# A change to a kernel

A Trainium2 kernel in raw Bass. Each change is traced through the code before it is run; then its result is given, and at the end why.

## The inputs

From the reference program:

~~~python
D_MODEL = 1024
BATCH = 1
SEQ = 128
DEPTH = 2
DEC_BATCH = 1
DEC_SEQ = 512
PAST_LEN = 128
GRID_W = 64
EPS = 1e-6
HG_HEADS = 8
HG_DK = 64
HG_DV = 64
HG_CHUNK = 32
FORGET_FLOOR = 1e-6
MLA_HEADS = 8
MLA_Q_LORA = 384
MLA_KV_LORA = 256
MLA_NOPE = 64
MLA_ROPE = 32
MLA_V = 64
MLA_SCALE = (MLA_NOPE + MLA_ROPE) ** -0.5
ROPE_AXIS_DIM = MLA_ROPE // 2
ROPE_BASE = 10000.0
Q_BLOCK = 128
MIX_WIDTH = HG_HEADS * HG_DV + MLA_HEADS * MLA_V
IN_WIDTHS = (HG_HEADS * HG_DK, HG_HEADS * HG_DK, HG_HEADS * HG_DK, HG_HEADS * HG_DV, HG_HEADS * HG_DV, MLA_Q_LORA, MLA_KV_LORA, MLA_ROPE)
IN_WIDTH = 3 * HG_HEADS * HG_DK + 2 * HG_HEADS * HG_DV + MLA_Q_LORA + MLA_KV_LORA + MLA_ROPE
PEER_HEADS = 8
PEER_NKEYS = 128
PEER_EXPERTS = PEER_NKEYS * PEER_NKEYS
PEER_DQ = 256
PEER_TOPK = 16
TOK_BLOCK = 128
kernel_name = 'hymba_hgrn2_mla_peer_diffusion_step'
~~~

The reference program's inputs, by name, type and shape:

~~~text
x_prompt: float32 [1, 128, 1024]
x_sample: float32 [1, 512, 1024]
cache_ckv: float32 [1, 2, 128, 256]
cache_kpe: float32 [1, 2, 128, 32]
state_hgrn: float32 [1, 2, 2, 8, 64, 64]
c: float32 [1, 1024]
c_ctx: float32 [1024]
w_ada: float32 [2, 1024, 6144]
b_ada: float32 [2, 6144]
norm_mix: float32 [2, 1024]
w_in: float32 [2, 1024, 3232]
hgrn_lb_logits: float32 [2, 2, 512]
hgrn_norm: float32 [2, 64]
mla_q_norm: float32 [2, 384]
mla_wqb: float32 [2, 384, 768]
mla_kv_norm: float32 [2, 256]
mla_wkvb: float32 [2, 256, 1024]
w_out: float32 [2, 1024, 1024]
norm_ffn: float32 [2, 1024]
peer_wq: float32 [2, 1024, 2048]
peer_keys: float32 [2, 2, 8, 128, 128]
peer_u: float32 [2, 16384, 1024]
peer_v: float32 [2, 16384, 1024]
final_norm: float32 [1024]
~~~

## The kernel

This version passes the check below. Parts that the changes do not touch are left out, as marked.

~~~python
from contextlib import ExitStack
import numpy as np
import concourse.bass as bass
from concourse import mybir
ALU = mybir.AluOpType
ACT = mybir.ActivationFunctionType
AX = mybir.AxisListType
F32 = mybir.dt.float32
I32 = mybir.dt.int32
U32 = mybir.dt.uint32
U8 = mybir.dt.uint8
P = 128
D = 1024
KC = D // P
DEPTH = 2
EPS = 1e-6
FLOOR = 1e-6
SEQ, DEC, PAST = 128, 512, 128
TILES = (SEQ // P, DEC // P)
PASSES = [(g, l) for l in range(DEPTH) for g in range(2)]
NT = [TILES[g] for g, _ in PASSES]
U0 = [sum(NT[:p]) for p in range(4)]
NU = sum(NT)
H, DK = 8, 64
QL, KVL, ROPE, DQ = 384, 256, 32, 96
SCALE = float(64 + 32) ** -0.5
NK, TOPK = 128, 16
EXPERTS = NK * NK
N_IN, N_OUT, N_WQ = 26, 8, 16
N_ADA, SECT = 48, 8
WR = 3
GR = 10
CU = 2
CV = 2
WG = 16
NG = P // WG
WCH = 2
NCU = H * TOPK // CU
NCV = H * TOPK // CV
LEVELS = (1, 2, 4, 8, 16, 32, 64)
MERGED = 5
LV = len(LEVELS) + 2
BATCHES = [[(0, 1)], [(0, 4)], [(0, 1)], [(0, 3), (3, 4)]]
def masks():
# ... lines 45 to 47 left out
    for i, c in enumerate(LEVELS[:MERGED]):
        out[(i + 1) // 3, (i + 1) % 3] = (s // (2 * c) == t // (2 * c)) & (s // c % 2 != t // c % 2)
    return out
def modulations(l, lo, hi):
    out = []
    for j in range(lo, hi):
        out.append((("ada", l, j), 1.5))
# ... lines 55 to 81 stand in the diff
    return [(("topk", u, hh), 7.5) for hh in range(H)] + [(("soft", u), 2)]
def spread(a, b):
    def placed(steps):
        total, at, out = sum(us for _, us in steps), 0.0, []
        for step, us in steps:
# ... lines 87 to 125 stand in the diff
        pieces = int(a[1] % SECT > 0) + int(a[1] % SECT == SECT - 1)
        return {"it": 1 + pieces, "ia": 1, "id": pieces}
    if name == "adafin":
        return {"mods": 1}
    if name == "norm":
        n = 4 if a[2] else 2
        return {"ms": 1, "rt": 1, "xn": 1, "tp": n, "te": n}
    if name == "inp":
        return {"it": 1, "ia": 1}
# ... lines 135 to 148 stand in the diff
        p = a[0]
        n = 2 * NT[p] + PASSES[p][0]
        return {"tp": n, "te": n}
    if name in ("kn", "va"):
        n = H if name == "kn" else NT[a[0]] + PASSES[a[0]][0]
# ... lines 154 to 187 left out
    for step in PLAN + [("end",)]:
# ... lines 189 to 193 left out
PLACE = {step: k for k, step in enumerate(PLAN)}
def before(k, name):
    return TALLY[k].get(name, 0)
def after(step, name):
    return TALLY[PLACE[step] + 1].get(name, 0)
def weight_tiles():
    out = []
    for k, step in enumerate(PLAN):
        name, a = step[0], step[1:]
        it, wu = before(k, "it"), before(k, "wu")
        if name == "ada":
            srcs = [("w_ada", (a[0], a[1]))]
        elif name == "inp":
            p, _, j = a
# ... lines 208 to 221 left out
    for k, step in enumerate(PLAN):
        if step[0] in ("u", "v"):
# ... lines 224 to 228 left out
WEIGHTS = weight_tiles()
GATHERS = gathers()
# ... lines 231 to 233 left out
def build(nc, A, O):
    with ExitStack() as ctx:
# ... lines 236 to 243 left out
        hT = sb("hT", [P, KC, DEC])
        hflat = hT[:, :, :].rearrange("p a b -> p (a b)")
        cqT = hT[:, 0:3, :]
        ckvT = hflat[:, 1536:2816].rearrange("p (a b) -> p a b", a=2)
        mT = hflat[:, 3072:4096].rearrange("p (c t) -> p c t", t=P)
        wring = sb("wring", [P, WR, KC, P])
        wqb = sb("wqb", [P, 3, H * DQ])
        wkvb = sb("wkvb", [P, 2, H * P])
        keysT = wkvb[:, :, :].rearrange("p c (s k) -> p (c s) k", k=NK)
# ... lines 253 to 255 left out
        wqbf = wqb[:, :, :].rearrange("p a b -> p (a b)")
        QP = wqbf[:, 0:1024].rearrange("p (b g t) -> p b g t", b=2, t=P)
        KX = wqbf[:, 1024:2048].rearrange("p (b g t) -> p b g t", b=2, t=P)
# ... lines 259 to 264 stand in the diff
        V = sb("V", [P, 4, 512])
        att = V
        GT = sb("GT", [P, 4, 512])
# ... lines 268 to 273 left out
        ckv = lat[:, 1536:2816].rearrange("p (t n) -> p t n", n=KVL)
        kpe = lat[:, 2816:2976].rearrange("p (t n) -> p t n", n=ROPE)
# ... lines 276 to 280 left out
        rt = xn[:, 0:512].rearrange("p (i n) -> p i n", i=4)
        KTn = xn[:, :].rearrange("p (d g t) -> p d g t", d=2, t=P)
        ring = sb("ring", [P, GR, D])
# ... lines 284 to 286 left out
        S = sb("S", [P, 2, 4, DK])
# ... lines 288 to 295 left out
        part = hflat[:, 2816:3072].rearrange("p (b n) -> p b n", b=2)
        bada = sb("bada", [P, DEPTH, N_ADA])
        nrm = sb("nrm", [P, DEPTH, 2, KC])
        mods = sb("mods", [P, DEPTH, N_ADA, 2])
        Am = sb("Am", [P, DEPTH, 2, KC, 2])
# ... lines 301 to 308 stand in the diff
        st = sb("st", [P, 4])
        sty = sb("sty", [P, 4])
# ... lines 311 to 334 left out
        pp = ps("pp", [P, 2, 1024])
# ... lines 336 to 338 left out
        s_row = sem("s_row")
# ... lines 340 to 344 left out
        s_keys = sem("s_keys")
        s_Sst = sem("s_Sst")
        s_out = sem("s_out")
# ... lines 348 to 351 left out
        C = {name: sem("s_" + name) for name in (
            "it",
            "ia",
            "id",
            "tp",
            "te",
# ... lines 358 to 395 left out
        def both(a, b):
# ... lines 397 to 399 left out
        def state_in(t, d, nt):
            first = t == 0 if d == 0 else t == nt - 1
# ... lines 402 to 405 left out
        def _(sp):
            for dst, src in consts:
                sp.dma_start(dst, src).then_inc(s_const, 16)
            n = 0
            for k, step in enumerate(PLAN):
                name, a = step[0], step[1:]
                while n < len(WEIGHTS) and WEIGHTS[n][3] == k:
                    array, index, _, _ = WEIGHTS[n]
                    if n >= WR:
                        which, value = WEIGHTS[n - WR][2]
                        sp.wait_ge(C[which], value)
                    src = A[array]
                    for i in index:
                        src = src[i]
                    dst = wring[:, n % WR, :, 0:src.shape[2]] if src.shape[2] < P else wring[:, n % WR]
                    sp.dma_start(dst, src).then_inc(s_w[n % WR], 16)
                    n += 1
# ... lines 423 to 455 stand in the diff
                        sp.wait_ge(C["it"], after(("sc", 3, NT[3] - 1, H - 1), "it"))
                        sp.wait_ge(C["td"], before(len(PLAN), "td"))
                        sp.dma_start(frow, A["frow"]).then_inc(s_frow, 16)
                    sp.wait_ge(C["y"], i + 1)
                    sp.dma_start(O["y"][i], yt[:, i % 2, :]).then_inc(s_yst[i % 2], 16)
            sp.wait_ge(s_out, 16 * 4)
            sp.wait_ge(s_Sst, 16 * 2)
            sp.wait_ge(s_yst[0], 16 * 3)
            sp.wait_ge(s_yst[1], 16 * 2)
        @block.gpsimd
        def _(pool):
            pool.iota(iota16[:, :], [[1, TOPK]], base=0, channel_multiplier=0,
                      allow_small_or_imprecise_dtypes=True).then_inc(s_const, 16)
            for n, (u, col, table, _) in enumerate(GATHERS):
                if table == "peer_u":
                    rows = eidx[:, u % 3, col:col + 1]
                    if col % TOPK == 0:
                        pool.wait_ge(C["eh"], H * u + col // TOPK + 1)
                else:
                    rows = eidxT[:, u % 3, token(col):token(col) + 1]
                    if col == 0:
                        pool.wait_ge(C["te"], after(("soft", u), "te"))
                if n >= GR:
                    which, value = GATHERS[n - GR][3]
                    pool.wait_ge(C[which], value)
# ... lines 481 to 488 left out
        def _(pe):
# ... lines 490 to 505 left out
            def transposes(pieces, signal=True):
# ... lines 507 to 514 left out
                ins.then_inc(C["tp"], 1)
                return n % 2
            def copied():
                pe.wait_ge(C["te"], freed["te"])
            def gate_row(which, g, l):
                b = pair("ia")
                pe.wait_ge(C["id"], after(("ada", l, (3 * which + 3) * SECT - 1), "id"))
# ... lines 522 to 526 left out
            def norm(k, p, t, which):
# ... lines 528 to 530 left out
                if which:
                    copied()
                    for i in range(2):
                        transposes([mT[:, 4 * i + c, :] for c in range(4)])
            def project(k, p, b, j):
                t0, t1 = BATCHES[p][b]
                if j == 0:
# ... lines 538 to 553 stand in the diff
                lv = before(PLACE["hg", p, t, 0], "lv")
# ... lines 555 to 561 stand in the diff
                            for e, r in enumerate(rows):
                                ins = nc.tensor.matmul(out[:, e * 512 + gg * P:e * 512 + (gg + 1) * P], Kt[r, d, gg, :],
                                                       sigq[r, gg, cols], start=(d == 0), stop=(d == 1))
                    ins.then_inc(C["it"], 1)
                    return
                if m < LV - 1:
                    out = pair("id" if m <= MERGED else "ia")
                    pe.wait_ge(C["lv"], lv + m)
# ... lines 570 to 576 left out
                pe.wait_ge(C["id"], after(("hg", p, t, MERGED), "id"))
                pe.wait_ge(C["ia"], after(("hg", p, t, LV - 2), "ia"))
# ... lines 579 to 583 left out
                pe.wait_ge(C["lv"], lv + LV - 1)
# ... lines 585 to 587 left out
                for d in range(2):
                    for gg in range(4):
                        for e in range(2):
                            hh = 2 * gg + e
                            at = 512 + 256 * d + gg * DK
                            ins = nc.tensor.matmul(out[64 * e:64 * e + 64, at:at + DK], KTn[:, d, gg, 64 * e:64 * e + 64],
# ... lines 594 to 601 stand in the diff
                for hh in range(H):
                    gg, e = hh // 2, hh % 2
                    r = slice(64 * e, 64 * e + 64)
                    for d in range(2):
                        ins = nc.tensor.matmul(out[:, 512 * e + gg * DK:512 * e + (gg + 1) * DK],
                                               sigq[r, 4 + 4 * d + gg, t * P:(t + 1) * P],
                                               state_in(t, d, NT[p])[r, gg, :], start=(d == 0), stop=(d == 1))
                ins.then_inc(C["it"], 1)
            def latents_T(k, p):
                g = PASSES[p][0]
                pe.wait_ge(C["cn"], before(k, "cn"))
# ... lines 613 to 618 left out
            def keys_T(k, p):
                keys = (NT[p] + PASSES[p][0]) * P
                pe.wait_ge(s_wb, 32 * (p + 1))
                for hh in range(H):
                    b = pair("ia")
                    for k0 in range(0, keys, 512):
                        kn = min(512, keys - k0)
# ... lines 626 to 638 left out
            def queries(k, p, t):
                b = pair("ia")
                for half in range(2):
                    for c in range(3):
                        ins = nc.tensor.matmul(b[:, half * 512:half * 512 + QL], cqT[:, c, t * P:(t + 1) * P],
                                               wqb[:, c, half * QL:(half + 1) * QL], start=(c == 0), stop=(c == 2))
                ins.then_inc(C["it"], 1)
                pe.wait_ge(C["ia"], freed["ia"])
                if PASSES[p][0]:
                    pe.wait_ge(C["qr"], before(k, "qr") + 1)
                for i in range(2):
                    transposes([qn[:, (4 * i + c) * DQ:(4 * i + c + 1) * DQ] for c in range(4)])
                copied()
            def scores(k, p, t, hh):
                keys = (NT[p] + PASSES[p][0]) * P
                b = pair("ia")
                for k0 in range(0, keys, 512):
                    kn = min(512, keys - k0)
# ... lines 657 to 659 left out
            def head(k, p, t, hh):
                kt_n = NT[p] + PASSES[p][0]
                hi = hh % 2
# ... lines 663 to 673 left out
            def project_chunk(i, by, product):
# ... lines 675 to 677 left out
                for j in range(i * WCH, (i + 1) * WCH):
                    wt = wtile()
# ... lines 680 to 682 left out
            def output(k, p, t, i):
                if i == 0:
                    g, l = PASSES[p]
                    gate_row(0, g, l)
                    pe.wait_ge(C["hg"], before(k, "hg"))
# ... lines 688 to 691 left out
                project_chunk(i, "id", lambda out, w, m, c: nc.tensor.matmul(
                    out, m, w, start=(c == 0), stop=(c == KC - 1)))
            def peer_queries(k, p, t, i):
                if i == 0:
                    copied()
                project_chunk(i, "ia", lambda out, w, m, c: nc.tensor.matmul(
# ... lines 698 to 704 stand in the diff
                        ins = nc.tensor.matmul(b[:, a * P:(a + 1) * P], qpT[:, 8 * i + a, :], keysT[:, 8 * i + a, :],
                                               start=True, stop=True)
                    ins.then_inc(C["it"], 1)
            def modulation(k, l, j):
                def columns(i):
                    b = pair("id")
                    ins = nc.tensor.matmul(b[:, 0:2], part[:, i % 2, :], pick2[:, :], start=True, stop=True)
                    ins.then_inc(C["it"], 1)
                wt = wtile()
# ... lines 714 to 726 left out
            def sum_v(k, u, c):
# ... lines 728 to 732 left out
                rows = [landed(pe, "peer_v", u, col) for col in cols]
# ... lines 734 to 748 left out
            def finish(k, u):
                p = max(q for q in range(4) if U0[q] <= u)
                gate_row(1, *PASSES[p])
# ... lines 752 to 758 stand in the diff
                if step[0] in do:
                    do[step[0]](k, *step[1:])
        @block.scalar
        def _(act):
            def got_t(n):
                act.wait_ge(C["tp"], n + 1)
# ... lines 765 to 770 left out
            def root(k, dst, src):
                act.wait_ge(C["ms"], before(k, "ms") + 1)
                nc.scalar.activation(dst, src, ACT.Sqrt).then_inc(C["rt"], 1)
            def norm(k, p, t, which):
                g, l = PASSES[p]
                if t == 0:
                    act.wait_ge(C["mods"], after(("adafin", l, which), "mods"))
                root(k, st[:, 2:3], st[:, 1:2])
                n = before(k, "tp")
                for i in range(2):
# ... lines 781 to 787 stand in the diff
                if which:
                    u = U0[p] + t
                    if u >= 2:
                        act.wait_ge(C["gu"], H * TOPK * (u - 1))
                    for i in range(2):
                        src = got_t(n + 2 + i)
                        copy(h2[:, u % 2, 512 * i:512 * (i + 1)].rearrange("p (c t) -> p c t", t=P), src)\
                            .then_inc(C["te"], 1)
            def project(k, p, b, j):
                g = PASSES[p][0]
                t0, t1 = BATCHES[p][b]
                nt, w = t1 - t0, (t1 - t0) * P
# ... lines 800 to 819 left out
            def start_tile(k, p, t):
                cols = slice(t * P, (t + 1) * P)
                act.wait_ge(C["fg"], before(k, "fg"))
                act.wait_ge(C["lv"], before(k, "lv"))
# ... lines 824 to 827 left out
                    copy(Pt[:, 1 - d], f[d])
                ins = nc.scalar.activation(Xt[:, :, :, :].rearrange("p d g t -> p (d g) t"), sigq[:, 4:12, cols],
# ... lines 830 to 839 stand in the diff
                        copy(KTn[:, d], got_t(n + d)).then_inc(C["te"], 1)
                    src = got_pair(before(k, "it"))
                    copy(o[:, t, :], src[:, 0:512])
                    copy(Uc[:, :, t, :], src[:, 512:1024].rearrange("p (d n) -> p d n", d=2)).then_inc(C["ia"], 1)
                elif m > MERGED:
                    c = LEVELS[m - 1]
                    src = got_pair(before(k, "it")).rearrange("p (a t) -> p a t", t=P)
                    act.wait_ge(C["id"], after(("hg", p, t, MERGED), "id"))
# ... lines 848 to 851 left out
            def latents(k, p):
                root(k, st8[:, 2, :], st8[:, 1, :])
            def out_norm(k, p, t):
                root(k, st8[:, 2, :], st8[:, 1, :])
            def latents_T(k, p):
                n = before(k, "tp")
                if not PASSES[p][0]:
                    act.wait_ge(s_Sst, 16 * (PASSES[p][1] + 1))
                for t in range(NT[p]):
                    copy(cqT[:, :, t * P:(t + 1) * P], got_t(n)[:, 0:3, :]).then_inc(C["te"], 1)
                    n += 1
                for t in range(NT[p] + PASSES[p][0]):
# ... lines 864 to 866 left out
                    copy(kT[64:96, :, t * P:(t + 1) * P],
                         src[0:ROPE, 2:3, :].to_broadcast([ROPE, H, P])).then_inc(C["te"], 1)
            def keys_T(k, p):
                keys = (NT[p] + PASSES[p][0]) * P
                for hh in range(H):
                    copy(kT[0:64, hh, 0:keys], got_pair(before(k, "it") + hh)[0:64, 0:keys]).then_inc(C["ia"], 1)
            def values(k, p):
                for t in range(NT[p] + PASSES[p][0]):
# ... lines 875 to 880 stand in the diff
                    copy(QT[0:DQ, 4 * i:4 * i + 4, :], got_t(before(k, "tp") + i)[0:DQ, :, :]).then_inc(C["te"], 1)
            def scores(k, p, t, hh):
                keys = (NT[p] + PASSES[p][0]) * P
                b = got_pair(before(k, "it"))
                if hh == 0:
                    act.wait_ge(s_out, 32 * (PASSES[p][1] + 1))
# ... lines 887 to 892 left out
            def head(k, p, t, hh):
# ... lines 894 to 896 left out
                copy(PT[:, hh % 2, 0:a, :], got_t(n)[:, 0:a, :]).then_inc(C["te"], 1)
                if kt_n > 4:
                    copy(PT[:, hh % 2, 4, :], got_t(n + 1)[:, 0, :]).then_inc(C["te"], 1)
            def output(k, p, t, step):
                if step:
                    return
# ... lines 903 to 908 stand in the diff
                    return
                i = step * WCH // 8
# ... lines 911 to 916 left out
            def soft(k, u):
# ... lines 918 to 920 left out
                if u >= 3:
                    act.wait_ge(C["gv"], H * TOPK * (u - 2))
                copy(eidxT[:, u % 3, :], src[:, 0, :]).then_inc(C["te"], 1)
            def gelu(k, u):
                act.wait_ge(C["dot"], u + 1)
                nc.scalar.activation(gl[:, :], dot[:, :], ACT.Gelu).then_inc(C["gl"], 1)
                copy(wvT[:, :], got_t(before(k, "tp"))[:, 0, :]).then_inc(C["te"], 1)
                act.wait_ge(C["te"], before(k, "te") + 1)
                for group in range(2):
                    place(u, group)
            def place(u, group):
# ... lines 932 to 935 left out
                dst = wz[:, at:at + 32 * WG].rearrange("p (i q z) -> p i q z", q=4, z=32)[:, :, :, 0]
# ... lines 937 to 955 left out
            do = {"ada": modulation, "norm": norm, "inp": project, "hg": recurrence, "hgfin": out_norm,
# ... lines 957 to 964 left out
        def _(dve):
# ... lines 966 to 972 left out
            def rms(k, src, junk, s, n):
                link(v.tensor_tensor_reduce(junk, src, src, 1.0, 0.0, ALU.mult, ALU.add, s[:, 0:1]))
                v.tensor_scalar(s[:, 1:2], s[:, 0:1], 1.0 / n, EPS, ALU.mult, ALU.add).then_inc(C["ms"], 1)
                dve.wait_ge(C["rt"], before(k, "rt") + 1)
                link(v.reciprocal(s[:, 3:4], s[:, 2:3]))
            def norm(k, p, t, which):
# ... lines 979 to 984 stand in the diff
                g, l = PASSES[p]
                t0, t1 = BATCHES[p][b]
                dve.wait_ge(C["ia"], before(k, "ia"))
                for d in range(2):
                    for a in range(4):
                        f = sigq[:, 4 + 4 * d + a, t0 * P:t1 * P]
# ... lines 991 to 994 left out
            def recurrence(k, p, t, step):
                first = PLACE["hg", p, t, 0]
                lv, it = before(first, "lv"), before(k, "it")
                cols = slice(t * P, (t + 1) * P)
                qt = sigq[:, 0:4, cols]
                def double(c):
                    pb, pf, xb, xf = halves(Pt, 0, c), halves(Pt, 1, c), halves(Xt, 0, c), halves(Xt, 1, c)
                    m = 4 * P // (2 * c)
                    dst = both(xb[:, :, 1, :], xf[:, :, 0, :])
                    end = both(pb[:, :, 0, 0:1], pf[:, :, 1, c - 1:c])
                    link(v.tensor_tensor(dst, dst, end.to_broadcast([P, 2, m, c]), ALU.mult))
                    dst = both(pb[:, :, 0, :], pf[:, :, 1, :])
                    end = both(pb[:, :, 1, 0:1], pf[:, :, 0, c - 1:c])
                    link(v.tensor_tensor(dst, dst, end.to_broadcast([P, 2, m, c]), ALU.mult))
                def operands(m):
                    c = LEVELS[m - 1]
                    if m >= 3:
                        dve.wait_ge(C["it"], after(("hg", p, t, m - 2), "it"))
# ... lines 1013 to 1021 left out
                    v.tensor_tensor(qb[:, :, :, 1, :], pf[:, :, :, 1, :], q[:, :, :, 1, :], ALU.mult).then_inc(C["lv"], 1)
                def through():
                    dve.wait_ge(C["it"], after(("hg", p, t, LV - 3), "it"))
# ... lines 1025 to 1029 left out
                    v.tensor_tensor(QP[:, 0], Xt[:, 0], Kt[:, 1], ALU.mult).then_inc(C["lv"], 1)
                def merge(m):
# ... lines 1032 to 1039 left out
                        ins = v.copy_predicated(Asb[:, :, :], where, src)
                    ins.then_inc(C["id"], 1)
                    dve.wait_ge(C["id"], before(k, "id") + 1)
# ... lines 1043 to 1049 stand in the diff
                    operands(step + 1)
                else:
                    through()
                if step <= MERGED:
                    merge(step)
            def states(k, p):
                nt = NT[p]
                dve.wait_ge(s_sw, 16 * n_small(p))
                dve.wait_ge(C["ia"], after(("hg", p, nt - 1, LV - 1), "ia"))
                tmp = xn[:, 0:512].rearrange("p (d g n) -> p d g n", d=2, n=DK)
                for i in range(nt - 1):
                    tb_ = nt - 1 - i
                    old = S[:, :, :, :] if i == 0 else both(state_in(i, 0, nt), state_in(tb_, 1, nt))
                    new = both(Uc[:, 0, i], Uc[:, 1, tb_]).rearrange("p d (g n) -> p d g n", n=DK)
                    decay = both(Dt[:, 0, i], Dt[:, 1, tb_]).unsqueeze(3).to_broadcast([P, 2, 4, DK])
                    link(v.tensor_tensor(tmp, old, decay, ALU.mult))
                    ins = v.tensor_tensor(new, tmp, new, ALU.add)
                    if i + 1 < nt - 1:
# ... lines 1068 to 1086 stand in the diff
                link(v.tensor_reduce(st8[:, 0, :], sq, AX.X, ALU.add))
                v.tensor_scalar(st8[:, 1, :], st8[:, 0, :], 1.0 / DK, EPS, ALU.mult, ALU.add).then_inc(C["ms"], 1)
                dve.wait_ge(C["rt"], before(k, "rt") + 1)
                link(v.reciprocal(st8[:, 3, :], st8[:, 2, :]))
                link(v.tensor_tensor(ov, ov, st8[:, 3, :].unsqueeze(2).to_broadcast([P, H, DK]), ALU.mult))
                link(v.tensor_tensor(ov, ov, hrow[:, l, :].unsqueeze(1).to_broadcast([P, H, DK]), ALU.mult))
                v.tensor_tensor(o[:, t, :], o[:, t, :], GT[:, t, :], ALU.mult).then_inc(C["hg"], 1)
# ... lines 1094 to 1102 left out
            def latents(k, p):
                g, nt = PASSES[p][0], NT[p]
                dve.wait_ge(s_sw, 16 * n_small(p))
                dve.wait_ge(s_row, 32 * (p + 1))
# ... lines 1107 to 1130 left out
            def queries(k, p, t):
                if not PASSES[p][0]:
                    return
                dve.wait_ge(C["tp"], before(k, "tp"))
                dve.wait_ge(C["ia"], before(k, "ia") + 1)
                qv = qn.rearrange("p (h n) -> p h n", n=DQ)
                for ax in range(2):
                    vec = qv[:, :, 64 + 16 * ax:80 + 16 * ax].rearrange("p h (two n) -> p h two n", two=2)
                    cs = [rope[:, i, t, 8 * ax:8 * ax + 8].unsqueeze(1).to_broadcast([P, H, 8]) for i in range(2)]
                    ins = rotate(vec, 8, cs[0], cs[1])
                    if ax == 0:
                        link(ins)
                ins.then_inc(C["qr"], 1)
            def scores(k, p, t, hh):
                keys = (NT[p] + PASSES[p][0]) * P
# ... lines 1146 to 1166 left out
                v.tensor_tensor(x[:, g + t, :], x[:, g + t, :], xn[:, :], ALU.add).then_inc(C["id"], 1)
# ... lines 1168 to 1216 left out
            def dots(k, u, c):
# ... lines 1218 to 1220 left out
                for i in range(CU):
                    rows = landed(dve, "peer_u", u, c * CU + i)
# ... lines 1223 to 1251 left out
            def modulation(k, l, j):
                n, done = before(k, "it") + 1, before(k, "id")
                cols = ([j - 1] if j % SECT else []) + ([j] if j % SECT == SECT - 1 else [])
                for i, col in enumerate(cols):
                    dve.wait_ge(C["it"], n + i + 1)
                    v.tensor_tensor(mods[:, l, col, :], pp[:, (n + i) % 2, 0:2],
                                    bada[:, l, col:col + 1].to_broadcast([P, 2]), ALU.add).then_inc(C["id"], 1)
            def modulation_end(k, l, which):
                dve.wait_ge(C["id"], before(k, "id"))
# ... lines 1261 to 1279 left out
            link(v.tensor_tensor(lt[:, 3], lt[:, 0], lt[:, 1], ALU.add))
            link(v.reciprocal(lt[:, 3], lt[:, 3]))
            link(v.tensor_tensor(lt[:, 0], lt[:, 0], lt[:, 3], ALU.mult))
            link(v.tensor_tensor(lt[:, 1], lt[:, 1], lt[:, 3], ALU.mult))
            link(v.tensor_tensor(lb[:, :, 0, :], lt[:, 0], lt[:, 0], ALU.subtract))
# ... lines 1285 to 1291 stand in the diff
                if step[0] in do:
                    do[step[0]](k, *step[1:])
def kernel(**inputs):
# ... lines 1295 to 1299 left out
    def rows(a):
# ... lines 1301 to 1338 left out
    A = {k: nc.dram_tensor(f"in_{k}", v.shape, mybir.dt.from_np(v.dtype), kind="ExternalInput").ap()
         for k, v in arrays.items()}
    O = {k: nc.dram_tensor(f"out_{k}", s, F32, kind="ExternalOutput").ap() for k, s in outs.items()}
# ... lines 1342 to 1344 left out
    state = r["out_state"].transpose(0, 2, 3, 1, 4).reshape(1, DEPTH, 2, H, DK, DK)
    return (y[None, :SEQ], y[None, SEQ:], r["out_ckv"][None], r["out_kpe"][None], state)
~~~

## The check

Each version is built for the chip and then run in the instruction-level simulator with its race detector on. The run must end, and the outputs must be finite and agree with the reference within bounds. A version can fail by a data race, a semaphore race, a deadlock, NaN or inf, wrong values, a read of memory that it has not written, or a refusal by the build. The simulator fills memory that was never written with NaN and refuses most reads of bytes that still belong to an earlier tile.

## Change 1, to the kernel above

~~~diff
--- before.py
+++ after.py
@@ -55,27 +55,34 @@
         if j % (3 * SECT) == 2 * SECT - 1:
             out.append((("adafin", l, j // (3 * SECT)), 1))
     return out
+def norms(p, b):
+    return [(("norm", p, t, 0), 8) for t in range(*BATCHES[p][b])]
 def projections(p, b, lo=0, hi=N_IN):
     t0, t1 = BATCHES[p][b]
-    out = [(("norm", p, t, 0), 8) for t in range(t0, t1)] if lo == 0 else []
-    out += [(("inp", p, b, j), 2 * max(1, (t1 - t0) * 0.9)) for j in range(lo, hi)]
+    out = [(("inp", p, b, j), 2 * max(1, (t1 - t0) * 0.9)) for j in range(lo, hi)]
     if hi == N_IN:
-        out += ([(("small", p), 0)] if b == 0 else []) + [(("fgate", p, b), 4)]
+        out.append((("fgate", p, b), 4))
+        out += [(("small", p), 0)] if b == 0 else []
+        out += [(("rows", p), 0), (("latn", p), 3 + 3 * NT[p])] if b == len(BATCHES[p]) - 1 else []
     return out
 def scans(p, t0, t1):
     return [(("hg", p, t, m), 4) for t in range(t0, t1) for m in range(LV)]
 def keys_values(p):
-    nt, big = NT[p], 3.5 if PASSES[p][0] else 1
-    out = [(("hgS", p), 5)] if PASSES[p][0] else []
-    out += [(("hgfin", p, t), 4) for t in range(nt)]
-    return out + [(("latn", p), 3 + 3 * nt), (("latT", p), 3 * nt), (("kn", p), 10 * big), (("va", p), 4 * big)]
-def tile(p, t):
+    nt, g = NT[p], PASSES[p][0]
+    out = [(("wb", p), 0)]
+    if g:
+        out += [(("hgS", p), 5)] + [(("hgo", p, t), 2) for t in range(nt)]
+    out += [(("latT", p), 3 * nt), (("kn", p), 20 if g else 6), (("va", p), 9 if g else 2), (("keys", p), 0)]
+    return out + [(("hgfin", p, t), 4) for t in range(nt)]
+def attention(p, t):
     out = [(("q", p, t), 8), (("sc", p, t, 0), 2)]
     for hh in range(H):
         if hh + 1 < H:
             out.append((("sc", p, t, hh + 1), 3))
         out.append((("pv", p, t, hh), 4))
-    out += [(("outp", p, t, i), 5) for i in range(N_OUT // WCH)] + [(("norm", p, t, 1), 10)]
+    return out
+def queries(p, t):
+    out = [(("outp", p, t, i), 5) for i in range(N_OUT // WCH)] + [(("norm", p, t, 1), 10)]
     return out + [(("wq", p, t, i), 5) for i in range(N_WQ // WCH)] + [(("score", p, t), 6)]
 def choice(p, t):
     u = U0[p] + t
@@ -87,39 +94,58 @@
             out.append(((at + us / 2) / total, step))
             at += us
         return out
-    both = sorted([(x, 0, i, step) for i, (x, step) in enumerate(placed(a))]
+    merged = sorted([(x, 0, i, step) for i, (x, step) in enumerate(placed(a))]
                   + [(x, 1, i, step) for i, (x, step) in enumerate(placed(b))])
-    return [step for _, _, _, step in both]
+    return [step for _, _, _, step in merged]
+def spread_pairs(a, b):
+    return [(step, 3) for step in spread(a, b)]
+def chosen_and_read(p, t, beside):
+    u = U0[p] + t
+    heads = choice(p, t)
+    share = TOPK // CU
+    out = [heads[0], heads[1]]
+    for hh in range(2, H):
+        out += [(("u", u, c), 2.6) for c in range((hh - 2) * share, (hh - 1) * share)] + [heads[hh]]
+    return spread(out + [heads[H]], beside), [(("u", u, c), 1) for c in range((H - 2) * share, NCU)]
 def plan():
-    first, last = modulations(0, 0, 2 * SECT), modulations(0, 2 * SECT, N_ADA)
-    out = [step for step, _ in first + projections(0, 0)]
-    out += spread(scans(0, 0, 1), last)
-    out += [step for step, _ in keys_values(0) + tile(0, 0) + choice(0, 0)]
-    beside_u = {0: projections(1, 0), 4: keys_values(2) + tile(2, 0),
-                5: projections(3, 0, 13) + projections(3, 1) + scans(3, 0, 2)}
-    beside_v = {0: scans(1, 0, 4), 4: choice(2, 0) + projections(3, 0, 0, 13),
-                5: scans(3, 2, 4) + keys_values(3) + tile(3, 0)}
-    after = {0: keys_values(1) + tile(1, 0) + choice(1, 0), 5: choice(3, 0)}
-    for p in (1, 3):
-        for t in range(1, NT[p]):
-            beside_u[U0[p] + t - 1] = tile(p, t)
-            beside_v[U0[p] + t - 1] = choice(p, t)
-    beside_v[1] = spread(beside_v[1], modulations(1, 0, N_ADA // 2))
-    beside_v[2] = spread(beside_v[2], modulations(1, N_ADA // 2, N_ADA))
-    beside_v[1], beside_v[2] = [[(step, 4) for step in beside_v[u]] for u in (1, 2)]
-    beside_v[3] += projections(2, 0) + scans(2, 0, 1)
-    beside_v[NU - 1] = [(("y", u), 3) for u in range(NU - 5, NU - 1)]
+    def alone(steps):
+        return [step for step, _ in steps]
+    out = alone(modulations(0, 0, 2 * SECT) + norms(0, 0) + projections(0, 0))
+    out += spread(scans(0, 0, 1), modulations(0, 2 * SECT, 3 * SECT))
+    out += spread(keys_values(0) + attention(0, 0), modulations(0, 3 * SECT, 5 * SECT))
+    out += alone(queries(0, 0))
+    entry = {0: (0, 0, norms(1, 0) + projections(1, 0, 0, 16)), 1: (1, 0, []), 6: (3, 0, [])}
+    ahead = {1: keys_values(1) + attention(1, 0) + queries(1, 0)}
+    beside_u = {0: projections(1, 0, 16, 20) + modulations(0, 5 * SECT, N_ADA), 1: attention(1, 1),
+                2: attention(1, 2) + queries(1, 2) + attention(1, 3),
+                3: keys_values(2) + attention(2, 0) + [(("keys", 1), 0)] + queries(1, 3),
+                4: norms(3, 0) + projections(3, 0),
+                5: norms(3, 1) + projections(3, 1) + scans(3, 3, 4) + keys_values(3)[:6],
+                6: attention(3, 1), 7: attention(3, 2) + queries(3, 2), 8: attention(3, 3) + queries(3, 3)}
+    beside_v = {0: projections(1, 0, 20) + scans(1, 0, 4),
+                1: queries(1, 1) + spread_pairs(choice(1, 1), modulations(1, 0, N_ADA // 2)),
+                2: modulations(1, N_ADA // 2, N_ADA) + choice(1, 2) + norms(2, 0) + projections(2, 0) + scans(2, 0, 1),
+                3: choice(1, 3) + [(("keys", 2), 0)] + queries(2, 0) + choice(2, 0),
+                4: scans(3, 0, 3), 5: keys_values(3)[6:] + attention(3, 0) + queries(3, 0),
+                6: queries(3, 1) + choice(3, 1), 7: choice(3, 2), 8: choice(3, 3),
+                9: [(("y", u), 3) for u in range(NU - 5, NU - 1)]}
     for u in range(NU):
-        out += spread([(("u", u, c), 1) for c in range(NCU)], beside_u.get(u, []))
+        out += alone(ahead.get(u, []))
+        rest = [(("u", u, c), 1) for c in range(NCU)]
+        if u in entry:
+            steps, rest = chosen_and_read(*entry[u])
+            out += steps
+        out += spread(rest, beside_u.get(u, []))
         out.append(("gelu", u))
-        out += spread([(("v", u, c), 1) for c in range(NCV)], beside_v.get(u, []))
+        out += spread([(("v", u, c), 1) for c in range(NCV)], beside_v[u])
         out.append(("fin", u))
-        out += [step for step, _ in after.get(u, [])]
     return out + [("y", NU - 1)]
 PLAN = plan()
 def token(col):
     return 32 * (col % 4) + col // 4
 PLACED = {(g - 1) * WG // CV + 1: g for g in range(2, NG)}
+def same_batch(p, t, other):
+    return any(t0 <= t < t1 and t0 <= other < t1 for t0, t1 in BATCHES[p])
 def raises(step):
     name, a = step[0], step[1:]
     if name == "ada":
@@ -135,14 +161,18 @@
     if name == "hg":
         m = a[2]
         if m == LV - 1:
-            return {"it": 1, "ia": 1, "tp": 2, "te": 2, "o": 1, "hk": int(a[1] + 1 < NT[a[0]])}
-        return {"it": 1, "id" if m <= MERGED else "ia": 1, "lv": 1, "hk": int(a[1] == m == 0)}
+            return {"it": 1, "ia": 1, "tp": 2, "te": 2, "o": 1, "hk": int(same_batch(a[0], a[1], a[1] + 1))}
+        return {"it": 1, "id" if m <= MERGED else "ia": 1, "lv": 1, "hk": int(m == 0 and not same_batch(a[0], a[1] - 1, a[1]))}
     if name == "hgS":
         return {"S": 1}
     if name == "fgate":
         return {"fg": 1}
     if name == "hgfin":
-        return {"ms": 1, "rt": 1, "hg": 1} | ({"it": 1, "id": 1} if PASSES[a[0]][0] else {})
+        return {"ms": 1, "rt": 1, "hg": 1}
+    if name == "hgo":
+        return {"it": 1, "id": 1}
+    if name == "keys":
+        return {"kl": 1}
     if name == "latn":
         return {"ms": 1, "rt": 1, "cn": 1}
     if name == "latT":
@@ -259,6 +289,7 @@
         Pt = wkvb[:, 0, :].rearrange("p (d g t) -> p d g t", d=2, t=P)
         Xt = wkvb[:, 1, :].rearrange("p (d g t) -> p d g t", d=2, t=P)
         Asb = hflat[:, 3072:4096].rearrange("p (a t) -> p a t", t=P)
+        hT1 = hflat[:, 2048:3072].rearrange("p (c t) -> p c t", t=P)
         Uc = hflat[:, 0:2048].rearrange("p (d t n) -> p d t n", d=2, t=4)
         kT = U[:, 0:5120].rearrange("p (h k) -> p h k", h=H)
         vatt = U[:, 5120:7680].rearrange("p (a n) -> p a n", n=512)
@@ -301,8 +332,8 @@
         lbl = sb("lbl", [P, 2, DEPTH, 4])
         lb = sb("lb", [P, 2, DEPTH, 4])
         omlb = sb("omlb", [P, 2, DEPTH, 4])
-        qrow = hflat[:, 3072:3072 + QL]
-        kvrow = hflat[:, 3072 + QL:3072 + QL + KVL]
+        qrow = hflat[:, 2048:2048 + QL]
+        kvrow = hflat[:, 2048 + QL:2048 + QL + KVL]
         hrow = sb("hrow", [P, DEPTH, DK])
         frow = U[:, 0:D]
         yt = U[:, D:3 * D].rearrange("p (b d) -> p b d", b=2)
@@ -423,33 +454,34 @@
                 if name == "small":
                     p, = a
                     g, l = PASSES[p]
-                    if p:
+                    if g:
                         sp.wait_ge(C["it"], after(("score", p - 1, NT[p - 1] - 1), "it"))
                         sp.wait_ge(C["tk"], U0[p])
                         sp.wait_ge(C["tp"], after(("soft", U0[p] - 1), "tp"))
-                    if g:
                         sp.dma_start(ckv[:, 0, :], A["cache_ckv"][l]).then_inc(s_sw, 16)
                         sp.dma_start(kpe[:, 0, :], A["cache_kpe"][l]).then_inc(s_sw, 16)
                         sp.dma_start(S[:, :, :, :], A["state"][l]).then_inc(s_sw, 16)
-                elif name == "latn":
+                elif name == "rows":
+                    p, = a
+                    sp.wait_ge(C["it"], after(("inp", p, len(BATCHES[p]) - 1, N_IN - 1), "it"))
+                    sp.dma_start(qrow[:, :], A["qrow"][PASSES[p][1]]).then_inc(s_row, 16)
+                    sp.dma_start(kvrow[:, :], A["kvrow"][PASSES[p][1]]).then_inc(s_row, 16)
+                elif name == "wb":
                     p, = a
                     g, l = PASSES[p]
                     sp.wait_ge(C["it"], after(("hg", p, NT[p] - 1, LV - 1), "it"))
-                    sp.dma_start(qrow[:, :], A["qrow"][l]).then_inc(s_row, 16)
-                    sp.dma_start(kvrow[:, :], A["kvrow"][l]).then_inc(s_row, 16)
                     sp.dma_start(wkvb[:, :, :], A["wkvb"][l]).then_inc(s_wb, 16)
                     sp.dma_start(wqb[:, :, :], A["wqb"][l]).then_inc(s_wb, 16)
-                    if g:
-                        continue
-                    sp.wait_ge(C["ia"], after(("hg", p, 0, LV - 1), "ia"))
-                    sp.dma_start(O["state"][l], Uc[:, :, 0, :].rearrange("p d (g n) -> p d g n", n=DK)).then_inc(s_Sst, 16)
-                    sp.wait_ge(C["cn"], before(k, "cn") + 1)
-                    sp.dma_start(O["ckv"][l], ckv[:, 0, :]).then_inc(s_out, 16)
-                    sp.dma_start(O["kpe"][l], kpe[:, 0, :]).then_inc(s_out, 16)
-                elif name == "va":
-                    p = a[0]
-                    sp.wait_ge(C["it"], before(k + 1, "it"))
-                    sp.dma_start(keysT, A["keys"][PASSES[p][1]]).then_inc(s_keys, 16)
+                    if not g:
+                        sp.wait_ge(C["ia"], after(("hg", p, 0, LV - 1), "ia"))
+                        sp.dma_start(O["state"][l], Uc[:, :, 0, :].rearrange("p d (g n) -> p d g n", n=DK))\
+                            .then_inc(s_Sst, 16)
+                        sp.wait_ge(C["cn"], after(("latn", p), "cn"))
+                        sp.dma_start(O["ckv"][l], ckv[:, 0, :]).then_inc(s_out, 16)
+                        sp.dma_start(O["kpe"][l], kpe[:, 0, :]).then_inc(s_out, 16)
+                elif name == "keys":
+                    sp.wait_ge(C["it"], before(k, "it"))
+                    sp.dma_start(keysT, A["keys"][PASSES[a[0]][1]]).then_inc(s_keys, 16)
                 elif name == "y":
                     i = a[0] - (NU - 5)
                     if i == 0:
@@ -538,16 +570,17 @@
                     copied()
                 wt = wtile()
                 out = pair("ia")
+                h = hT if b == 0 else hT1
                 if j < 12:
                     n = (t1 - t0) * P
                     for c in range(KC):
-                        ins = nc.tensor.matmul(out[:, 0:n], wt[:, c, :], hT[:, c, t0 * P:t1 * P],
+                        ins = nc.tensor.matmul(out[:, 0:n], wt[:, c, :], h[:, c, 0:n],
                                                start=(c == 0), stop=(c == KC - 1))
                 else:
                     m = P if j < N_IN - 1 else ROPE
                     for t in range(t0, t1):
                         for c in range(KC):
-                            ins = nc.tensor.matmul(out[:, (t - t0) * P:(t - t0) * P + m], hT[:, c, t * P:(t + 1) * P],
+                            ins = nc.tensor.matmul(out[:, (t - t0) * P:(t - t0) * P + m], h[:, c, (t - t0) * P:(t - t0 + 1) * P],
                                                    wt[:, c, 0:m], start=(c == 0), stop=(c == KC - 1))
                 ins.then_inc(C["it"], 1)
             def recurrence(k, p, t, m):
@@ -555,7 +588,7 @@
                 cols = slice(t * P, (t + 1) * P)
                 rows = [slice(0, 64), slice(64, 128)]
                 if m == 0:
-                    pe.wait_ge(C["hk"], before(k, "hk") + int(t == 0))
+                    pe.wait_ge(C["hk"], before(k, "hk") + int(not same_batch(p, t - 1, t)))
                     out = pair("id")
                     for gg in range(4):
                         for d in range(2):
@@ -594,8 +627,6 @@
                                                    V[:, t, hh * DK:(hh + 1) * DK], start=True, stop=True)
                 ins.then_inc(C["it"], 1)
             def from_state(k, p, t):
-                if not PASSES[p][0]:
-                    return
                 out = pair("id")
                 pe.wait_ge(s_sw, 16 * n_small(p))
                 pe.wait_ge(C["S"], before(k, "S"))
@@ -698,7 +729,7 @@
                     out, w, m, start=(c == 0), stop=(c == KC - 1)))
             def sub_key_scores(k, p, t):
                 pe.wait_ge(C["ia"], freed["ia"])
-                pe.wait_ge(s_keys, 16 * (p + 1))
+                pe.wait_ge(s_keys, 16 * before(k, "kl"))
                 for i in range(2):
                     b = pair("ia")
                     for a in range(8):
@@ -752,7 +783,7 @@
             pe.wait_ge(s_const, CONST + 16)
             pe.wait_ge(s_cond, 1)
             pe.wait_ge(s_zero, 2)
-            do = {"norm": norm, "inp": project, "hg": recurrence, "hgfin": from_state, "latT": latents_T, "kn": keys_T,
+            do = {"norm": norm, "inp": project, "hg": recurrence, "hgo": from_state, "latT": latents_T, "kn": keys_T,
                   "va": values, "q": queries, "sc": scores, "pv": head, "outp": output, "wq": peer_queries, "score": sub_key_scores,
                   "ada": modulation, "soft": soft, "gelu": gelu, "v": sum_v, "fin": finish}
             for k, step in enumerate(PLAN):
@@ -781,7 +812,10 @@
                     src = got_t(n + i)
                     for c in range(4):
                         kc = 4 * i + c
-                        dst = mT[:, kc, :] if which else hT[:, kc, t * P:(t + 1) * P]
+                        if which:
+                            dst = mT[:, kc, :]
+                        else:
+                            dst = hT[:, kc, t * P:(t + 1) * P] if t < BATCHES[p][0][1] else hT1[:, kc, :]
                         ins = nc.scalar.activation(dst, src[:, c, :], ACT.Identity, scale=Am[:, l, which, kc, g:g + 1],
                                                    bias=mods[:, l, 3 * which * KC + kc, g:g + 1])
                     ins.then_inc(C["te"], 1)
@@ -830,10 +864,10 @@
                                            ACT.Identity, scale=0.0, bias=one[:, :])
                 ins.then_inc(C["hk"], 1)
             def recurrence(k, p, t, m):
-                if m == 0 and t == 0:
+                if m == 0 and not same_batch(p, t - 1, t):
                     start_tile(k, p, t)
                 elif m == LV - 1:
-                    if t + 1 < NT[p]:
+                    if same_batch(p, t, t + 1):
                         start_tile(k, p, t + 1)
                     n = before(k, "tp")
                     for d in range(2):
@@ -875,6 +909,7 @@
                     copy(vatt[:, t, :], got_pair(before(k, "it") + t)[:, 0:512]).then_inc(C["ia"], 1)
             def queries(k, p, t):
                 b = got_pair(before(k, "it"))
+                act.wait_ge(C["hg"], before(k, "hg"))
                 copy(qn.rearrange("p (a n) -> p a n", a=2), b.rearrange("p (a n) -> p a n", a=2)[:, :, 0:QL])\
                     .then_inc(C["ia"], 1)
                 for i in range(2):
@@ -903,6 +938,8 @@
                 for i in range(2):
                     copy(mT[:, 4 * i:4 * i + 4, :], got_t(before(k, "tp") + i)).then_inc(C["te"], 1)
                 act.wait_ge(C["td"], before(k, "td"))
+                act.wait_ge(C["hg"], before(k, "hg"))
+                act.wait_ge(C["cn"], before(k, "cn"))
                 copy(xn[:, :], got_pair(before(k, "it"))).then_inc(C["ia"], 1)
             def peer_queries(k, p, t, step):
                 if (step + 1) * WCH % 8:
@@ -979,6 +1016,8 @@
                 g = PASSES[p][0]
                 if before(k, "tp"):
                     dve.wait_ge(C["tp"], before(k, "tp"))
+                if not which and t == BATCHES[p][-1][0] > 0:
+                    dve.wait_ge(C["it"], after(("hg", p, t - 1, LV - 1), "it"))
                 rms(k, x[:, g + t, :], xn[:, :], st, D)
                 v.tensor_scalar(xn[:, :], x[:, g + t, :], st[:, 3:4], None, ALU.mult).then_inc(C["xn"], 1)
             def forget(k, p, b):
@@ -1043,7 +1082,7 @@
                 if step == LV - 1:
                     return
                 if step == 0:
-                    dve.wait_ge(C["hk"], before(k, "hk") + int(t == 0))
+                    dve.wait_ge(C["hk"], before(k, "hk") + int(not same_batch(p, t - 1, t)))
                 else:
                     double(LEVELS[step - 1])
                 if step < len(LEVELS):
@@ -1068,19 +1107,19 @@
                         link(ins)
                 ins.then_inc(C["S"], 1)
                 dve.wait_ge(C["S"], before(k, "S") + 1)
+            def from_state(k, p, t):
+                n = before(k, "it")
+                dve.wait_ge(C["it"], n + 1)
+                src = pp[:, n % 2, :].rearrange("p (e m) -> p e m", e=2)[:, :, 0:256]
+                dst = o[:, t, :].rearrange("p (g e n) -> p e g n", e=2, n=DK)
+                v.tensor_tensor(dst, src.rearrange("p e (g n) -> p e g n", n=DK), dst, ALU.add).then_inc(C["id"], 1)
+                dve.wait_ge(C["id"], before(k, "id") + 1)
             def out_norm(k, p, t):
                 l = PASSES[p][1]
                 if before(k, "tp"):
                     dve.wait_ge(C["tp"], before(k, "tp"))
                 if t == 0:
                     dve.wait_ge(C["ia"], after(("hg", p, NT[p] - 1, LV - 1), "ia"))
-                if PASSES[p][0]:
-                    n = before(k, "it")
-                    dve.wait_ge(C["it"], n + 1)
-                    src = pp[:, n % 2, :].rearrange("p (e m) -> p e m", e=2)[:, :, 0:256]
-                    dst = o[:, t, :].rearrange("p (g e n) -> p e g n", e=2, n=DK)
-                    v.tensor_tensor(dst, src.rearrange("p e (g n) -> p e g n", n=DK), dst, ALU.add).then_inc(C["id"], 1)
-                    dve.wait_ge(C["id"], before(k, "id") + 1)
                 ov = o[:, t, :].rearrange("p (h n) -> p h n", n=DK)
                 sq = xn[:, 0:512].rearrange("p (h n) -> p h n", n=DK)
                 link(v.tensor_tensor(sq, ov, ov, ALU.mult))
@@ -1285,7 +1324,7 @@
             link(v.tensor_tensor(lt[:, 2], lt[:, 0], lt[:, 1], ALU.add))
             link(v.tensor_tensor(lb[:, :, 1, :], lt[:, 2], lt[:, 0], ALU.subtract))
             link(v.tensor_scalar(omlb[:, :, :, :], lb[:, :, :, :], -1.0, 1.0, ALU.mult, ALU.add))
-            do = {"norm": norm, "fgate": forget, "hg": recurrence, "hgS": states, "hgfin": out_norm, "latn": latents,
+            do = {"norm": norm, "fgate": forget, "hg": recurrence, "hgS": states, "hgo": from_state, "hgfin": out_norm, "latn": latents,
                   "q": queries, "sc": scores, "pv": head, "outp": output, "topk": topk, "soft": soft, "u": dots, "gelu": gelu,
                   "fin": finish, "y": result, "ada": modulation, "adafin": modulation_end}
             for k, step in enumerate(PLAN):
~~~

### Trace

1. The hunks in order, with what each touches.
 - Plan functions: `norms` split off; `projections` appends `fgate`, `small`, `rows`, `latn`; `keys_values` gains `wb`, `hgo`, `keys` and puts `hgfin` last; `tile` becomes `attention` and `queries`.
 - `plan()`: new interleaving. Pass 1 norms and projections 0..15 run beside the choice of unit 0, projections 16..19 and `modulations(0, 5 * SECT, N_ADA)` beside its u steps, projections 20..25 beside its v steps.
 - `raises`: `hk` counted by `same_batch`; `hgo` gives it, id; `keys` gives kl.
 - Buffers: `hT1` = hflat[2048:3072]; `qrow` moves to 2048:2432, `kvrow` to 2432:2688.
 - SP: `small`, `rows`, `wb`, `keys` DMAs; s_sw, s_row, s_wb, s_Sst, s_out, s_keys.
 - PE: `h = hT if b == 0 else hT1`; `hk` wait; `from_state` on `hgo`; `s_keys` against kl.
 - ACT: hT1 destination; tile start by batch; added waits on hg and cn before qn and xn writes.
 - DVE: wait on `it` before xn at a second batch; `hk` wait; `from_state` split from `out_norm`; `do` table.

2. Is the second batch of pass 3 placed correctly? BATCHES[3] = [(0,3),(3,4)]. For b=0, n=384 and `h[:, c, 0:n]` equals the old slice. For b=1, t0=3, n=128, so hT1[:, c, 0:128] matches. In the j>=12 branch, (t - t0) runs 0..2 for b=0 and is 0 for b=1. ACT sends t=3 to hT1 because `t < BATCHES[p][0][1]` is 3 < 3, false. For passes 0..2 every tile goes to hT. The shape [P, 8, 128] takes 1024 words, right for 2048:3072. The indices close.

3. Can hT1 overwrite something live? It covers hT chunks 4 and 5. The b=0 projections are all in `beside_u[4]`, and `norms(3, 1)` is in `beside_u[5]`. Its ACT write waits for the transposes, which PE issues after those matmuls; the Trainium skill's TensorE page says matmuls start and complete in program order. `Uc` ends at 2048 and `Asb` starts at 3072, so neither scan buffer is hit. KTn lives in xn; `dve.wait_ge(C["it"], after(("hg", p, t - 1, LV - 1), "it"))` with p=3, t=3 waits for the last read of tile 2. This closes.

4. Does the `hk` accounting meet? Pass 0, t=0: `same_batch(0,-1,0)` is false, so m=0 raises one. Pass 1: t=0 raises at m=0, and tiles 0,1,2 each raise one at LV-1 for their successor; tile 3 raises none. Pass 3: t=0 at m=0, t=0,1 at LV-1, t=2 none since (3,2,3) is in no common batch, and t=3 raises at m=0. ACT's `start_tile` conditions are the same, and PE and DVE add 1 to `before` exactly in those cases. Closed.

5. Are qrow and kvrow safe at 2048:2688? The `rows` DMA waits for the last `inp` matmul of the last batch. For pass 1 that is j=25, which ends the hT reads. `latn` follows at once, and ckvT (1536:2816) is written only at `latT`; PE waits on `cn` before those transposes. The rows are consumed by then. Uc ends at 2048 and Asb starts at 3072, so scans do not disturb them either.

6. Do keys come in the right version? `keysT` aliases wkvb. Order: keys 0, score (0,0), scans 1, wb 1, keys 1, scores (1,0), (1,1), (1,2), scans 2, wb 2, keys 2, the explicit keys 1 again, score (1,3), keys 2 again, score (2,0). Each later load waits `before(k, "it")`, after the prior scores. PE waits 16 * kl; a score step in the plan always has the kl count of its own latest load. The order holds on the printed lines.

7. Which other view lies inside hT while pass 1 holds it? `part = hflat[:, 2816:3072]` is untouched, two slots of 128. With DEC=512, chunk c of hT is flat c*512 to c*512+511; chunk 5 is 2560..3071. So part is hT[:, 5, 256:512], tiles t=2 and t=3 of chunk 5. Pass 1 has BATCHES[1] = [(0,4)], so ACT writes those columns in `hT[:, kc, t * P:(t + 1) * P]`. The question is whether any `ada` step stands between that and the last `inp` of pass 1.

8. Following the plan for u=0: `entry[0]` gives norms(1,0) for t=0..3 and `inp` 0..15. `beside_u[0]` is `projections(1, 0, 16, 20) + modulations(0, 5 * SECT, N_ADA)`: inp 16..19, then ada j=40..47. `beside_v[0]` begins `projections(1, 0, 20)`: inp 20..25. `spread` sorts by position and keeps each list's order. Eight `ada` steps therefore lie between inp 19 and inp 20, with no norm after them to refill hT.

9. Does an `ada` step really write part? PE reads `part[:, i % 2, :]` as the stationary operand for each column, i alternating, giving columns that DVE stores in `mods`. The producer's line is left out, but each of the columns 40..47 needs its own data there, and `raises` gives each `ada` an `ia`, with ACT's table holding `"ada": modulation`. Eight columns cycle both slots, so flat 2816..3071 is replaced. The pre-change plan ran pass 0 modulations only in pass 0, and pass 1's batch was wholly projected before `modulations(1, ...)` at units 1 and 2; the new plan alone creates this overlap.

10. Is the damage a race or an ordered overwrite? The product matmul of ada 40 follows inp 19 on PE, and the copy to part needs that product, so inp 19 has finished reading. At j=47, j % SECT is 7, so both pending columns are consumed within the step; their matmuls must follow the part writes, and inp 20 is later on the same in-order engine. The copy's wait line is left out, but the dependence through `it` and `ia` orders both sides. The overwrite is then ordered and finite: no detector report, no NaN.

11. What reads the damage? inp 20..25 with m=128 or 32 read `h[:, 5, 256:384]` for t=2 and `h[:, 5, 384:512]` for t=3. These are the q latent (20..22), kv latent (23, 24) and rope key (25). One of eight contraction chunks holds modulation partial products in place of normalised activations, for half of the decode tokens in layer 0. Keys, values and queries built from them are wrong, and all 512 decode tokens attend to those keys; y and the second layer follow.

12. Other `ada` placements: j=16..39 run beside pass 0's scans and attention, where Uc ends at 2048, ckvT at 2816 and Asb starts at 3072. Layer 1 modulations run at v of units 1 and 2; in unit 2 they precede `norms(2, 0)`. Both are clear of part.

13. `hgo` before `latT`: it reads states in Uc (0:2048) before cqT and ckvT overwrite them, and DVE's `out_norm` no longer needs PSUM. ACT's added `hg` and `cn` waits order the xn and qn writes after their DVE users. No earlier stop appears.

14. Weighing: the part overwrite is fixed by plan order and occurs on every schedule. Ordering through `it` and `ia` makes a race report the less likely form, possible only if a left-out wait is weaker. The forecast is finite outputs that disagree with the reference.

Verdict before the run: it gives wrong values (chance of passing: 5 in 100).

### Result

The version failed with a data race.

~~~text
RaceCondition: Single-core race (core 0)
WRITE(wkvb) without proper synchronization with prior op WRITE(wkvb) that updates s_keys to 48, but this WRITE only waited on s_keys >= 32. Both are SDMA packets (numbered per (queue, engine) ring, over the whole run, in the order their producers registered them): prior is packets on HWDGE queue of SP (qSPDynamicHW) engines 0,1,2,3,4,5,6,7,8,9,10,11,12,13,14,15 (#302 on engine 0); current is packets on HWDGE queue of SP (qSPDynamicHW) engines 0,1,2,3,4,5,6,7,8,9,10,11,12,13,14,15 (#303 on engine 0): same ring (engine 0), but no packet from #302 up to (not including) #303 carries DMB or WB, and [cut]
Prior Instruction I-637 :  SP DMACopy wait:S[s_it]>=431 out=[dt.float32@wkvb_set:[[2048, 128], [1, 2048]]] in=[dt.float32@in_keys_set+262144:[[2048, 128], [1, 2048]]] queue=qSPDynamicHW mode=Copy oob_is_err=True cce_op=AluOpType.bypass single_packet=False ant_dge_precooked=True  update:S[s_keys]+=16
Current Instruction I-639 :  SP DMACopy wait:S[s_it]>=440 out=[dt.float32@wkvb_set:[[2048, 128], [1, 2048]]] in=[dt.float32@in_keys_set:[[2048, 128], [1, 2048]]] queue=qSPDynamicHW mode=Copy oob_is_err=True cce_op=AluOpType.bypass single_packet=False ant_dge_precooked=True  update:S[s_keys]+=16
~~~

## Trying a fix

Two SP loads of keysT, an alias of wkvb, race. Counting `keys` steps: pass 0 makes s_keys 16, pass 1 makes 32, and `keys_values(2)` in `beside_u[3]` makes 48 (I-637). After `attention(2, 0)`, which reads no keysT, the explicit `("keys", 1)` issues I-639. Its s_it wait covers compute, not the landing of I-637; the last score waited only for 32. Step 6 missed this. One ring does not order writes; the message's ring detail is cut. Every `keys` load needs the earlier count first, and a wait there covers all reloads. Steps 7 to 11 show a separate fault: part overwrites pass 1's hT between inp 19 and 20. Modulations 40 to 47 belong before `norms(1, 0)`, beside pass 0's attention.

~~~diff
--- before.py
+++ after.py
@@ -113,9 +113,9 @@
     out = alone(modulations(0, 0, 2 * SECT) + norms(0, 0) + projections(0, 0))
     out += spread(scans(0, 0, 1), modulations(0, 2 * SECT, 3 * SECT))
-    out += spread(keys_values(0) + attention(0, 0), modulations(0, 3 * SECT, 5 * SECT))
+    out += spread(keys_values(0) + attention(0, 0), modulations(0, 3 * SECT, N_ADA))
     out += alone(queries(0, 0))
     entry = {0: (0, 0, norms(1, 0) + projections(1, 0, 0, 16)), 1: (1, 0, []), 6: (3, 0, [])}
     ahead = {1: keys_values(1) + attention(1, 0) + queries(1, 0)}
-    beside_u = {0: projections(1, 0, 16, 20) + modulations(0, 5 * SECT, N_ADA), 1: attention(1, 1),
+    beside_u = {0: projections(1, 0, 16, 20), 1: attention(1, 1),
                 2: attention(1, 2) + queries(1, 2) + attention(1, 3),
                 3: keys_values(2) + attention(2, 0) + [(("keys", 1), 0)] + queries(1, 3),
@@ -481,4 +481,5 @@
                         sp.dma_start(O["kpe"][l], kpe[:, 0, :]).then_inc(s_out, 16)
                 elif name == "keys":
+                    sp.wait_ge(s_keys, 16 * before(k, "kl"))
                     sp.wait_ge(C["it"], before(k, "it"))
                     sp.dma_start(keysT, A["keys"][PASSES[a[0]][1]]).then_inc(s_keys, 16)
~~~

The reload now waits for 48, and later loads for their own earlier counts; all those increments come from DMAs already issued, so no cycle arises. Modulations 40 to 47 join 24 to 39 in a stretch where part is free, and `adafin` still precedes the second norm. Counts are recomputed from PLAN. The remaining risk is a later fault in left-out lines, since the run stopped at unit 3; a pass is favoured. Chance of passing: 71 in 100.

The patched version gave wrong values.

~~~text
output 0 (1, 128, 1024): relative error 2.764e-05 (under 2e-2 is asked for); farthest at (0, 15, 611): -14.139432907104492 for -14.134066581726074
output 1 (1, 512, 1024): relative error 4.665e-01 (under 2e-2 is asked for); farthest at (0, 341, 803): -27.259794235229492 for 41.45259094238281
output 2 (1, 2, 128, 256): relative error 5.593e-06 (under 2e-2 is asked for); farthest at (0, 1, 53, 234): -0.3113694190979004 for -0.3111344575881958
output 3 (1, 2, 128, 32): relative error 5.999e-06 (under 2e-2 is asked for); farthest at (0, 1, 54, 14): -3.6903696060180664 for -3.6902148723602295
output 4 (1, 2, 2, 8, 64, 64): relative error 7.360e-06 (under 2e-2 is asked for); farthest at (0, 1, 1, 6, 53, 61): -0.09688742458820343 for -0.0966457650065422
~~~

### A second try, on top of the first

The race is gone; its patch let the run reach an ordered overwrite behind it. Only output 1 is wrong, farthest at token 341, that is decode tile 2; output 0 holds, so the passes with g = 0 do. One place in PLAN singles out tile 2: `beside_u[2]` runs `queries(1, 2)`, ending in its score, then `attention(1, 3)`, while `choice(1, 2)` stands in `beside_v[2]`. Everywhere else a tile's choice precedes the next attention. The shared buffer is in left-out lines, likely `lat`: `small` waits on tk before loading ckv and kpe, and attention's first `scores` waits on s_out. The top-k then likely reads attention values. Attention must follow the choice, yet precede `norms(2, 0)`, which overwrites cqT.

~~~diff
--- before.py
+++ after.py
@@ -118,5 +118,5 @@
     ahead = {1: keys_values(1) + attention(1, 0) + queries(1, 0)}
     beside_u = {0: projections(1, 0, 16, 20), 1: attention(1, 1),
-                2: attention(1, 2) + queries(1, 2) + attention(1, 3),
+                2: attention(1, 2) + queries(1, 2),
                 3: keys_values(2) + attention(2, 0) + [(("keys", 1), 0)] + queries(1, 3),
                 4: norms(3, 0) + projections(3, 0),
@@ -125,5 +125,5 @@
     beside_v = {0: projections(1, 0, 20) + scans(1, 0, 4),
                 1: queries(1, 1) + spread_pairs(choice(1, 1), modulations(1, 0, N_ADA // 2)),
-                2: modulations(1, N_ADA // 2, N_ADA) + choice(1, 2) + norms(2, 0) + projections(2, 0) + scans(2, 0, 1),
+                2: modulations(1, N_ADA // 2, N_ADA) + choice(1, 2) + attention(1, 3) + norms(2, 0) + projections(2, 0) + scans(2, 0, 1),
                 3: choice(1, 3) + [(("keys", 2), 0)] + queries(2, 0) + choice(2, 0),
                 4: scans(3, 0, 3), 5: keys_values(3)[6:] + attention(3, 0) + queries(3, 0),
~~~

Tile 2's scores now reach `choice(1, 2)` before attention of tile 3 begins, and that attention still ends before pass 2 rewrites hT. Attention beside v steps already occurs in unit 5, and all counts follow PLAN. The new neighbours are `attention(1, 3)` and `norms(2, 0)`: a missing wait between them would show as a race. The norm runs on DVE after attention's DVE work, which orders the later projections, so a pass is likely. Chance of passing: 80 in 100.

The patched version passed the check.

The run confirms that moving `attention(1, 3)` cures the wrong output 1; the patched version was not run on a chip. That `lat` is the shared buffer stays a guess at left-out lines. "Everywhere else a tile's choice precedes the next attention" is false: `attention(2, 0)` precedes `choice(1, 3)`, but also its score. Nor "must" attention follow the choice: before `queries(1, 2)` its data would also stay clear of tile 2's scores, as `attention(2, 0)` does before `queries(1, 3)`. The reason "which overwrites cqT" does not reach tile 3: `norms(2, 0)` writes columns 0:128 of each hT chunk, and `attention(1, 3)` reads columns 384:512 of cqT. On the printed lines this attention must at least precede `scans(2, 0, 1)`, since `QP` lies in wqb, which the `q` step reads. The modulations hunk was not tested alone.

## Why change 1 failed

A wait on `it` orders a new load after the matmuls that the count covers, and inherits the DMA counts that PE, or an engine whose work PE waited for, had waited for. In the failing version's printed lines only PE waits on `s_keys`, in `sub_key_scores`, and no score follows I-637 before I-639, so here the wait of I-639 does not show that I-637 has landed. Before the change the plan held one load per pass, at `va`, and that pass's scores waited for `16 * (p + 1)` before the next load.

The Trainium skill's DMA page says that DMAs on one queue are not ordered in completion. On a chip (not run) layer 1 bytes could land last and spoil score (1, 3). The wait for 64 in the failing version shows that both landed, not which was last.

The second fault follows another rule: a buffer that holds a tile's scores until its choice cannot take the next attention's data in between. The old plan kept it, since each `tile` ran attention before its own score and `choice` came before the next `tile`. Which buffer it is, and that it holds the scores, rests on left-out lines; the run shows only that the new order passes.

The trace in hindsight. Step 6 went wrong. It wrote down "keys 2, the explicit keys 1 again" side by side, then closed with "Each later load waits `before(k, "it")`, after the prior scores". It assumed that a score separates every two loads; its own list has none there.

No step asked how long a tile's scores stay live between its `score` and its choice. Splitting `tile` into `attention` and `queries` opened that gap in unit 2, and the run after the first try showed it as wrong values in output 1.

Steps 7 to 11 point to a different fault, the `part` overwrite of hT. The line that writes `part` is left out, and no run showed the fault: the race stopped this version before any output comparison, and the first try moved those modulations along with its new wait. Step 14 ranked that fault first, although wrong values are judged only after the run ends, while a race stops it midway. Step 13's "No earlier stop appears" was therefore false.

To carry over. When a plan change repeats or moves a DMA load into one buffer, check between each two consecutive loads that the second waits for the first one's full semaphore count, itself or through an engine that did. A count of finished matmuls does not by itself show it; here none of them had waited for the first load. When a change splits a step in two, also list what must stay live between the halves, and check each step that now runs there.
